# A change to a kernel

A Trainium2 kernel in Tile for eight cores. Each change is traced through the code before it is run; then its result is given, and at the end why.

## The inputs

From the reference program:

~~~python
D_MODEL = 2048
BATCH = 1
SEQ = 256
DEPTH = 1
GDN_HEADS = 8
GDN_HEAD_DIM = 128
GDN_WIDTH = GDN_HEADS * GDN_HEAD_DIM
CONV_WIDTH = 4
GDN_CHUNK = 64
MOBA_HEADS = 8
MOBA_HEAD_DIM = 128
MOBA_WIDTH = MOBA_HEADS * MOBA_HEAD_DIM
MOBA_BLOCK = 256
MOBA_TOPK = 3
MOBA_QCHUNK = 128
NORM_EPS = 1e-6
NEG_INF = -1e30
SPLITS = (3 * GDN_WIDTH, GDN_WIDTH, GDN_HEADS, GDN_HEADS, 3 * MOBA_WIDTH, MOBA_WIDTH, D_MODEL, D_MODEL)
IN_WIDTH = 3 * GDN_WIDTH + GDN_WIDTH + 2 * GDN_HEADS + 3 * MOBA_WIDTH + MOBA_WIDTH + 2 * D_MODEL
kernel_name = "hybrid_gdn_moba_gated_merge"
_drawn_inputs = setup_float32
def setup_float32(seed: int = 0) -> dict:
    key = jax.random.key(0)
    ks = jax.random.split(key, 12)
    f32 = jnp.float32
    x = jax.random.normal(ks[0], (BATCH, SEQ, D_MODEL), f32)
    pre_norm_w = 1.0 + 0.05 * jax.random.normal(ks[1], (DEPTH, D_MODEL), f32)
    w_in = jax.random.normal(ks[2], (DEPTH, D_MODEL, IN_WIDTH), f32) * (D_MODEL ** -0.5)
    conv_w = jax.random.normal(ks[3], (DEPTH, CONV_WIDTH, 3 * GDN_WIDTH), f32) * (CONV_WIDTH ** -0.5)
    a_log = jnp.log(jax.random.uniform(ks[4], (DEPTH, GDN_HEADS), f32, minval=1.0, maxval=16.0))
    dt = jnp.exp(jax.random.uniform(ks[5], (DEPTH, GDN_HEADS), f32, minval=np.log(1e-3), maxval=np.log(1e-1)))
    dt_bias = dt + jnp.log(-jnp.expm1(-dt))
    gdn_norm_w = 1.0 + 0.05 * jax.random.normal(ks[6], (DEPTH, GDN_HEAD_DIM), f32)
    w_branch_a = jax.random.normal(ks[7], (DEPTH, GDN_WIDTH, D_MODEL), f32) * (GDN_WIDTH ** -0.5)
    w_branch_b = jax.random.normal(ks[8], (DEPTH, MOBA_WIDTH, D_MODEL), f32) * (MOBA_WIDTH ** -0.5)
    w_out = jax.random.normal(ks[9], (DEPTH, D_MODEL, D_MODEL), f32) * (D_MODEL ** -0.5)
    post_norm_w = 1.0 + 0.05 * jax.random.normal(ks[10], (DEPTH, D_MODEL), f32)
    return {"x": x, "pre_norm_w": pre_norm_w, "w_in": w_in, "conv_w": conv_w, "a_log": a_log,
            "dt_bias": dt_bias, "gdn_norm_w": gdn_norm_w, "w_branch_a": w_branch_a,
            "w_branch_b": w_branch_b, "w_out": w_out, "post_norm_w": post_norm_w}
def setup_float32(seed=0):
    import zlib
    import numpy as np
    out = dict(_drawn_inputs(seed))
    spreads = {}
    factors = {}
    for name, (base, spread) in spreads.items():
        noise = np.random.default_rng([zlib.crc32(name.encode()), seed]).standard_normal(out[name].shape)
        drawn = base * np.exp(spread * noise) if base else spread * noise
        out[name] = __import__('jax').numpy.asarray(drawn.astype(out[name].dtype))
    for name, factor in factors.items():
        out[name] = (out[name] * factor).astype(out[name].dtype)
    return out
def setup_inputs():
    return {k: jnp.asarray(v).astype(jnp.bfloat16) for k, v in setup_float32(0).items()}
~~~

## The kernel

This version passes the check below.

~~~python
from concourse import mybir
import concourse.bass as bass
from concourse.libnrt import (
    TRN2_NUM_CORES_PER_NODE as NODE,
    PhysicalAddress,
    get_dma_mask_from_physical,
    logical_to_physical_core_id,
)
from concourse.kernels.custom_comms.operand import DstId, remote_transfer
ALU = mybir.AluOpType
ACTF = mybir.ActivationFunctionType
AX = mybir.AxisListType
BF = mybir.dt.bfloat16
F32 = mybir.dt.float32
F16 = mybir.dt.float16
SYNC = mybir.DependencyInfo(mybir.DependencyClass.Sync, mybir.DependencyReason.DATA)
NEG = -1e30
EPS = 1e-6
MESH = ("core_a", "core_b", "hbm")
def input_shard_spec():
    return {
        "w_branch_a": (None, None, MESH),
        "w_branch_b": (None, None, MESH),
        "w_out": (None, None, MESH),
        "post_norm_w": (None, MESH),
        "a_log": (None, MESH),
        "dt_bias": (None, MESH),
    }
def pair_plan(node_id_4):
    phys = [logical_to_physical_core_id(lg, node_id_4, trn_type="TRN2") for lg in range(NODE)]
    out = {}
    for lg, ps in enumerate(phys):
        taken, writes = 0, []
        for pd in phys[lg - lg % 2:lg - lg % 2 + 2]:
            free = get_dma_mask_from_physical(ps, pd) & ~taken
            mine = [e for e in range(16) if free >> e & 1][:8]
            assert len(mine) == 8
            m = sum(1 << e for e in mine)
            taken |= m
            writes.append((pd, m))
        out[ps] = (lg % 2, writes)
    return out
def root_plan(node_id_4):
    phys = [logical_to_physical_core_id(lg, node_id_4, trn_type="TRN2") for lg in range(NODE)]
    out = {}
    for lg, ps in enumerate(phys):
        pd = phys[lg - lg % 8]
        free = get_dma_mask_from_physical(ps, pd)
        mine = [e for e in range(16) if free >> e & 1][:8]
        assert len(mine) == 8
        out[ps] = (lg % 8, pd, sum(1 << e for e in mine))
    return out
def kernel(tc, ins, outs):
    nc = tc.nc
    x = ins["x"][0]
    w_in = ins["w_in"][0].rearrange("(k p) c -> p k c", p=128)
    groups = [list(range(8))]
    pairs = [pair_plan(i) for i in range(2)]
    roots = [root_plan(i) for i in range(2)]
    n_arms = NODE if pairs[0] == pairs[1] and roots[0] == roots[1] else 4 * NODE
    with tc.sbuf_pool(name="sb", bufs=1) as sb, tc.psum_pool(name="ps", bufs=1) as ps, tc.manual_schedule():
        mixer(tc, nc, ins, outs, x, w_in, groups, pairs, roots, n_arms, sb, ps)
def mixer(tc, nc, ins, outs, x, w_in, groups, pairs, roots, n_arms, sb, ps):
    def T(shape, dt, name, **kw):
        return sb.tile(shape, dt, name=name, **kw)
    BUFS = {"tr": 1, "pj": 3, "g": 4}
    def P(shape, tag, name, dt=F32):
        return ps.tile(shape, dt, name=name, tag=tag, bufs=BUFS[tag])
    flying = []
    def load(out, in_, depth=3, eng=nc.sync):
        d = eng.dma_start(out=out, in_=in_)
        if len(flying) >= depth:
            e = flying[-depth]
            tc.add_manual_dep(d.ins, e.ins.name, SYNC, reason="DMA turn")
        flying.append(d)
        return d
    nc.scalar.preload_act_table_set("natural_log_exp_and_others")
    prow = T([16, 128], BF, "prow")
    nc.scalar.dma_start(out=prow[:], in_=ins["pre_norm_w"][0].rearrange("(k p) -> k p", p=128))
    xt = T([128, 2, 2048], BF, "xt")
    xr = x.rearrange("(t p) d -> p t d", p=128)
    def load_x(c, eng):
        load(xt[:, :, c * 512:(c + 1) * 512], xr[:, :, c * 512:(c + 1) * 512], 8, eng)
    load_x(0, nc.sync)
    load_x(1, nc.scalar)
    load_x(2, nc.sync)
    load_x(3, nc.scalar)
    pid = nc.sync.partition_id()
    par = pid % 2
    pc0 = (pid // 2) * 256
    W = {}
    def load_w(name, col, parts, depth=3):
        if name not in W:
            W[name] = T([128, 16, 256], BF, name)
        for q in parts:
            load(W[name][:, 4 * q:4 * q + 4, :], w_in[:, 4 * q:4 * q + 4, bass.ds(col, 256)], depth)
    load_w("w1", pc0 + 1024 + par * 1024, range(4), 8)
    wba = T([128, 16, 16], BF, "wba")
    load(wba[:], w_in[:, :, 4096:4112], 8)
    sc2 = T([1, 2], BF, "sc2")
    nc.sync.dma_start(out=sc2[:, 0:1], in_=ins["a_log"][:, :])
    nc.sync.dma_start(out=sc2[:, 1:2], in_=ins["dt_bias"][:, :])
    load_w("w2", pc0 + par * 3072, range(4), 5)
    load_w("w3", pc0 + 4112 + par * 1024, range(4))
    load_w("w4", pc0 + 4112 + 2048 + par * 1024, range(4))
    load_w("wga", pid * 256 + 8208, range(4))
    wa = T([128, 8, 256], BF, "wa")
    war = ins["w_branch_a"][0].rearrange("(h p) c -> p h c", p=128)
    wb = T([128, 8, 256], BF, "wb")
    wbr = ins["w_branch_b"][0].rearrange("(h p) c -> p h c", p=128)
    load_w("wgb", pid * 256 + 8208 + 2048, range(4))
    for h in range(2):
        load(wa[:, 4 * h:4 * h + 4, :], war[:, 4 * h:4 * h + 4, :])
    for h in range(2):
        load(wb[:, 4 * h:4 * h + 4, :], wbr[:, 4 * h:4 * h + 4, :])
    wo = T([128, 16, 256], BF, "wo")
    wor = ins["w_out"][0].rearrange("(h p) c -> p h c", p=128)
    for h in range(4):
        load(wo[:, h * 4:(h + 1) * 4, :], wor[:, h * 4:(h + 1) * 4, :])
    pnw = T([128, 256], BF, "pnw")
    load(pnw[:], ins["post_norm_w"][:, :].to_broadcast([128, 256]))
    ones_b = T([128, 128], BF, "ones_b")
    nc.gpsimd.memset(ones_b[:], 1.0)
    identb = T([128, 128], BF, "identb")
    nc.gpsimd.affine_select(out=identb[:], in_=ones_b[:], pattern=[[-1, 128]], compare_op=ALU.is_equal,
                            fill=0.0, base=0, channel_multiplier=1)
    ones_f = T([128, 128], F32, "ones_f")
    nc.vector.memset(ones_f[:], 1.0)
    zb = T([128, 128], BF, "zb")
    nc.vector.memset(zb[:], 0.0)
    half_p = T([128, 2], F32, "half_p")
    nc.vector.memset(half_p[:], 0.5)
    half_n = T([128, 2], F32, "half_n")
    nc.vector.memset(half_n[:], -0.5)
    eps2 = T([128, 2], F32, "eps2")
    nc.vector.memset(eps2[:], EPS)
    rows = T([16, 128], BF, "rows")
    nc.vector.memset(rows[:], 0.0)
    rec = [T([128, 2, 260], BF, f"rec{i}") for i in range(4)]
    nc.vector.memset(rec[0][:, :, 0:4], 0.0)
    nc.vector.memset(rec[1][:, :, 0:4], 0.0)
    ev_a = T([128, 8, 256], BF, "ev_a")
    ev_b = T([128, 8, 256], BF, "ev_b")
    ev_m = T([128, 8, 256], BF, "ev_m")
    ev_n = [T([128, 8, 128], BF, f"ev_n{t}") for t in range(2)]
    ev_y = [T([128, 17, 65], F32, f"ev_y{c}") for c in range(2)]
    for e in ev_y:
        nc.vector.memset(e[:, 0:16, :], 0.0)
        nc.vector.memset(e[:, 16:17, :], 4 * EPS)
    pid_v = nc.vector.partition_id()
    warm = P([128, 128], "g", "warm")
    for i in range(19):
        nc.tensor.matmul(warm[:], lhsT=identb[:], rhs=identb[:], start=(i == 0), stop=(i == 18))
    pid_p = nc.gpsimd.partition_id()
    for s in (1, 2, 0):
        nc.gpsimd.dma_start(out=rows[4 * s:4 * s + 4, :],
                            in_=ins["conv_w"][0][:, bass.ds(pid_p * 128 + s * 1024, 128)])
    nc.gpsimd.dma_start(out=rows[12:13, :], in_=ins["gdn_norm_w"][:, :])
    cc_cm = tc.collective(replica_groups=groups, sems=13,
                          shared_outs=[r[:] for r in (*rec, ev_a, ev_b, ev_m, *ev_n, *ev_y)])
    cc = cc_cm.__enter__()
    tri_b = T([128, 128], BF, "tri_b")
    nc.gpsimd.affine_select(out=tri_b[:], in_=ones_b[:], pattern=[[1, 128]], compare_op=ALU.is_ge,
                            fill=0.0, base=0, channel_multiplier=-1)
    m_incl = T([128, 128], BF, "m_incl")
    nc.gpsimd.affine_select(out=m_incl[:], in_=zb[:], pattern=[[-1, 128]], compare_op=ALU.is_ge,
                            fill=NEG, base=0, channel_multiplier=1)
    tri_s = T([128, 128], F32, "tri_s")
    nc.gpsimd.affine_select(out=tri_s[:], in_=ones_f[:], pattern=[[1, 128]], compare_op=ALU.is_gt,
                            fill=0.0, base=0, channel_multiplier=-1)
    bd = T([128, 128], BF, "bd")
    bv = bd[:].rearrange("p (n b) -> p n b", b=16)
    nc.gpsimd.affine_select(out=bv, in_=ones_b[:].rearrange("p (n b) -> p n b", b=16), pattern=[[-16, 8], [0, 16]],
                            compare_op=ALU.is_ge, fill=0.0, base=0, channel_multiplier=1)
    nc.gpsimd.affine_select(out=bv, in_=bv, pattern=[[16, 8], [0, 16]],
                            compare_op=ALU.is_ge, fill=0.0, base=15, channel_multiplier=-1)
    bdc = T([128, 128], BF, "bdc")
    nc.gpsimd.tensor_tensor(bdc[:], ones_b[:], bd[:], ALU.subtract)
    identh = T([128, 128], F16, "identh")
    nc.gpsimd.tensor_copy(identh[:], identb[:])
    pcol = T([128, 16], F32, "pcol")
    ssx = T([128, 3, 2], F32, "ssx")
    junk = T([128, 1024], BF, "junk")
    hT = T([128, 16, 256], BF, "hT")
    def turn(c):
        pt = P([128, 4, 256], "g", f"pt{c}", BF)
        for k in range(4):
            for t in range(2):
                nc.tensor.transpose(pt[:, k, t * 128:(t + 1) * 128],
                                    xt[:, t, (4 * c + k) * 128:(4 * c + k + 1) * 128], identb[:])
        if c == 0:
            ps_r = P([128, 16], "pj", "ps_r", BF)
            nc.tensor.transpose(ps_r[:], prow[:], identb[0:16, 0:16])
            nc.vector.tensor_copy(pcol[:], ps_r[:])
        nc.vector.tensor_tensor(hT[:, 4 * c:4 * c + 4, :], pt[:],
                                pcol[:, 4 * c:4 * c + 4].unsqueeze(2).to_broadcast([128, 4, 256]), ALU.mult)
        if c != 2:
            c0 = min(c, 2)
            for t in range(2):
                nc.scalar.activation(junk[:, 0:(c + 1 - c0) * 512], xt[:, t, c0 * 512:(c + 1) * 512], ACTF.Square,
                                     scale=2048 ** -0.5, accum_out=ssx[:, c0, t:t + 1])
    first = {}
    def sec0(q):
        for j in range(2):
            if j not in first:
                first[j] = P([128, 256], "pj", f"pp0{j}")
            for k in range(4 * q, 4 * q + 4):
                nc.tensor.matmul(first[j][:], lhsT=W["w1"][:, k, j * 128:(j + 1) * 128], rhs=hT[:, k, :],
                                 start=(k == 0), stop=(k == 15))
    turn(0)
    turn(1)
    turn(2)
    turn(3)
    ms = T([128, 2], F32, "ms")
    ms0 = T([128, 2], F32, "ms0")
    nc.gpsimd.tensor_tensor(ms0[:], ssx[:, 0, :], eps2[:], ALU.add)
    ms1 = T([128, 2], F32, "ms1")
    nc.gpsimd.tensor_tensor(ms1[:], ssx[:, 1, :], ms0[:], ALU.add)
    rstd = T([128, 2], F32, "rstd")
    lnm = T([128, 2], F32, "lnm")
    for t in range(2):
        nc.scalar.activation(lnm[:, t:t + 1], ssx[:, 2, t:t + 1], ACTF.Ln, bias=ms1[:, t:t + 1])
    rhl = T([128, 2, 2], BF, "rhl")
    nc.scalar.activation(rhl[:, 0, :], lnm[:], ACTF.Exp, scale=-0.5)
    nc.scalar.activation(rstd[:], lnm[:], ACTF.Exp, scale=-0.5)
    nc.gpsimd.tensor_tensor(rhl[:, 1, :], rstd[:], rhl[:, 0, :], ALU.subtract)
    sec0(0)
    sec0(1)
    sec0(2)
    ps_rb = P([128, 256], "g", "ps_rb")
    for t in range(2):
        for i in range(2):
            nc.tensor.matmul(ps_rb[:, t * 128:(t + 1) * 128], lhsT=rhl[:, i, t:t + 1].to_broadcast([128, 128]),
                             rhs=identb[:], start=(i == 0), stop=(i == 1))
    rbc = T([128, 256], F32, "rbc")
    nc.scalar.copy(rbc[:], ps_rb[:])
    ps_c = P([128, 16], "g", "ps_c", BF)
    nc.tensor.transpose(ps_c[:], rows[:], identb[0:16, 0:16])
    ccol = T([128, 16], F32, "ccol")
    nc.vector.tensor_copy(ccol[:], ps_c[:])
    hw = T([128, 1], F32, "hw")
    nc.vector.tensor_scalar(hw[:], ccol[:, 12:13], 0.5, None, op0=ALU.mult)
    sc2f = T([1, 2], F32, "sc2f")
    nc.vector.tensor_copy(sc2f[:], sc2[:])
    diag = []
    for j in range(4):
        d = T([128, 128], BF, f"dg{j}")
        nc.vector.tensor_scalar(d[:], identb[:], ccol[:, 4 + j:5 + j], None, op0=ALU.mult)
        diag.append(d)
    sec0(3)
    ps_s = P([128, 2], "g", "ps_s")
    nc.tensor.matmul(ps_s[:], lhsT=ones_f[0:1, :], rhs=sc2f[:], start=True, stop=True)
    negA = T([128, 1], F32, "negA")
    nc.scalar.activation(negA[:], ps_s[:, 0:1], ACTF.Exp)
    sec = [T([128, 2, 256], BF, f"sec{i}") for i in range(4)]
    def swap(i):
        for arm in tc.SwitchCoreId([mybir.EngineType.Pool], n=n_arms):
            me, writes = pairs[arm.node_id_4 & 1][arm.pa.phys]
            tr = []
            for j, (dst, mask) in enumerate(writes):
                pa = PhysicalAddress.from_phys(dst)
                tr.append(remote_transfer(dst_ids=[DstId(rid=pa.rid, pnc=pa.pnc)], dma_engine_mask=mask,
                                          remote_sem=cc.sems[i].sem, src=sec[i][:, j, :],
                                          dst=rec[i][:, me, 4:260]))
            cc.remote_dma_fused(tr)
        cc.wait_inc(cc.sems[i], 16, acquire=[rec[i][:]])
    def gather(i, dst, src):
        inc = cc.remote_dma_broadcast_einops(dst[:], src[:], remote_sem=cc.sems[i], repeat="R p f -> S p R f")
        cc.wait_inc(cc.sems[i], inc, acquire=[dst[:]])
    for j in range(2):
        nc.vector.tensor_tensor(sec[0][:, j, :], first[j][:], rbc[:], ALU.mult)
    swap(0)
    tga = T([128, 2, 256], F32, "tga")
    tgb = T([128, 2, 256], F32, "tgb")
    def stream():
        pq = [P([128, 256], "pj", f"pp1{j}") for j in range(2)]
        for k in range(16):
            for j in range(2):
                nc.tensor.matmul(pq[j][:], lhsT=W["w2"][:, k, j * 128:(j + 1) * 128], rhs=hT[:, k, :],
                                 start=(k == 0), stop=(k == 15))
                if k == 15:
                    def out(j=j):
                        nc.vector.tensor_tensor(sec[1][:, j, :], pq[j][:], rbc[:], ALU.mult)
                        if j == 1:
                            swap(1)
                    held.append(out)
                yield
        for i, w in ((2, "w3"), (3, "w4")):
            for j in range(2):
                p = P([128, 256], "pj", f"pp{i}{j}")
                for k in range(16):
                    nc.tensor.matmul(p[:], lhsT=W[w][:, k, j * 128:(j + 1) * 128], rhs=hT[:, k, :],
                                     start=(k == 0), stop=(k == 15))
                    if k == 15:
                        nc.vector.tensor_tensor(sec[i][:, j, :], p[:], rbc[:], ALU.mult)
                        if j == 1:
                            swap(i)
                    yield
        for c in range(2):
            p = P([128, 256], "pj", f"pga{c}")
            for k in range(16):
                nc.tensor.matmul(p[:], lhsT=W["wga"][:, k, c * 128:(c + 1) * 128], rhs=hT[:, k, :],
                                 start=(k == 0), stop=(k == 15))
                if k == 15:
                    g = T([128, 256], F32, f"gga{c}")
                    nc.vector.tensor_tensor(g[:], p[:], rbc[:], ALU.mult)
                    nc.scalar.activation(tga[:, c, :], g[:], ACTF.Tanh, scale=0.5)
                yield
        for t, c in ((0, 0), (0, 1), (1, 0), (1, 1)):
            sl = slice(t * 128, (t + 1) * 128)
            if (t, c) != (0, 1):
                p = P([128, 2, 128], "pj", f"pgb{t}{c}")
            for k in range(16):
                nc.tensor.matmul(p[:, c, :], lhsT=W["wgb"][:, k, c * 128:(c + 1) * 128], rhs=hT[:, k, sl],
                                 start=(k == 0), stop=(k == 15))
                if k == 15 and (t, c) != (0, 0):
                    cs = slice(0, 2) if t == 0 else slice(c, c + 1)
                    n = cs.stop - cs.start
                    g = T([128, n, 128], F32, f"ggb{t}{c}")
                    nc.vector.tensor_tensor(g[:], p[:, cs, :], rbc[:, sl].unsqueeze(1).to_broadcast([128, n, 128]),
                                            ALU.mult)
                    nc.scalar.activation(tgb[:, cs, sl], g[:], ACTF.Tanh, scale=0.5)
                yield
    held = []
    left = stream()
    count = [0]
    def fill(n):
        for _ in range(n):
            if next(left, 0) != 0:
                count[0] += 1
    def flush():
        while held:
            held.pop(0)()
    def fill_to(n):
        fill(n - count[0])
    ps_ba = P([128, 2, 16], "g", "ps_ba")
    for t in range(2):
        for k in range(16):
            nc.tensor.matmul(ps_ba[:, t, :], lhsT=hT[:, k, t * 128:(t + 1) * 128], rhs=wba[:, k, :],
                             start=(k == 0), stop=(k == 15))
    dtb = T([128, 1], F32, "dtb")
    nc.vector.tensor_copy(dtb[:], ps_s[:, 1:2])
    ba = T([128, 2, 16], F32, "ba")
    for t in range(2):
        nc.vector.tensor_scalar(ba[:, t, :], ps_ba[:, t, :], rstd[:, t:t + 1], None, op0=ALU.mult)
    zg = T([128, 2], F32, "zg")
    nc.vector.tensor_scalar(zg[:], ba[:, :, bass.ds(pid_v + 8, 1)], dtb[:], None, op0=ALU.add)
    zabs = T([128, 2], F32, "zabs")
    nc.vector.scalar_tensor_tensor(zabs[:], zg[:], -1.0, zg[:], op0=ALU.mult, op1=ALU.min)
    zexp = T([128, 2], F32, "zexp")
    nc.scalar.activation(zexp[:], zabs[:], ACTF.Exp)
    zln = T([128, 2], F32, "zln")
    nc.scalar.activation(zln[:], zexp[:], ACTF.Ln, bias=1.0)
    bcol = T([128, 2], F32, "bcol")
    nc.vector.tensor_copy(bcol[:], ba[:, :, bass.ds(pid_v, 1)])
    zsp = T([128, 2], F32, "zsp")
    nc.vector.scalar_tensor_tensor(zsp[:], zg[:], 0.0, zln[:], op0=ALU.max, op1=ALU.add)
    gcol = T([128, 2], F32, "gcol")
    nc.vector.tensor_scalar(gcol[:], zsp[:], negA[:], -1.0, op0=ALU.mult, op1=ALU.mult)
    ghl = T([128, 2, 2], BF, "ghl")
    nc.vector.tensor_copy(ghl[:, 0, :], gcol[:])
    nc.vector.tensor_tensor(ghl[:, 1, :], gcol[:], ghl[:, 0, :], ALU.subtract)
    tb = T([128, 2], F32, "tb")
    nc.scalar.activation(tb[:], bcol[:], ACTF.Tanh, scale=0.5)
    beta = T([128, 2], F32, "beta")
    nc.vector.tensor_scalar(beta[:], tb[:], 0.5, 0.5, op0=ALU.mult, op1=ALU.add)
    def conv_pool(xp, s, name):
        r = None
        for j in range(4):
            m = T([128, 256], F32, f"cm{j}_{name}")
            nc.gpsimd.tensor_scalar(m[:], xp[:, 1 + j:257 + j], ccol[:, 4 * s + j:4 * s + j + 1], 1.0,
                                    op0=ALU.mult, op1=ALU.mult)
            if r is not None:
                a = T([128, 256], F32, f"ca{j}_{name}")
                nc.gpsimd.tensor_tensor(a[:], r[:], m[:], ALU.add)
                m = a
            r = m
        return r
    def silu2(pc, name):
        th = T([128, 256], F32, f"th_{name}")
        nc.scalar.activation(th[:], pc[:], ACTF.Tanh, scale=0.5)
        o = T([128, 256], BF, f"cs_{name}")
        nc.vector.scalar_tensor_tensor(o[:], th[:], 1.0, pc[:], op0=ALU.add, op1=ALU.mult)
        return o
    fill(14)
    pcv = conv_pool(rec[0][:, 1, :], 2, "v")
    pck = P([128, 256], "g", "pck")
    for j in range(4):
        nc.tensor.matmul(pck[:], lhsT=diag[j][:], rhs=rec[0][:, 0, 1 + j:257 + j], start=(j == 0), stop=(j == 3))
    fill(4)
    kT = silu2(pck, "k")
    sqk = T([128, 256], BF, "sqk")
    nc.scalar.activation(sqk[:], kT[:], ACTF.Square)
    ps_gc = P([128, 2], "g", "ps_gc")
    for i in range(2):
        nc.tensor.matmul(ps_gc[:], lhsT=tri_b[:], rhs=ghl[:, i, :], start=(i == 0), stop=(i == 1))
    gc = T([128, 2], F32, "gc")
    nc.vector.tensor_copy(gc[:], ps_gc[:])
    pd = P([128, 2, 128], "g", "pd")
    for t in range(2):
        for i in range(2):
            nc.tensor.matmul(pd[:, t, :], lhsT=ghl[:, i, t:t + 1].to_broadcast([128, 128]), rhs=tri_b[:],
                             start=(i == 0), stop=(i == 1))
    dm = T([128, 2, 128], F32, "dm")
    for t in range(2):
        nc.vector.tensor_scalar(dm[:, t, :], pd[:, t, :], gc[:, t:t + 1], 0.0, op0=ALU.subtract, op1=ALU.min)
    de = T([128, 2, 128], F32, "de")
    nc.scalar.activation(de[:], dm[:], ACTF.Exp)
    eg1 = T([128, 1], F32, "eg1")
    nc.scalar.activation(eg1[:], gc[:, 1:2], ACTF.Exp)
    egb = T([128, 128], F32, "egb")
    nc.scalar.activation(egb[:], pd[:, 1, :], ACTF.Exp)
    fill(4)
    ps_sk = P([128, 2], "g", "ps_sk")
    for t in range(2):
        nc.tensor.matmul(ps_sk[:, t:t + 1], lhsT=sqk[:, t * 128:(t + 1) * 128], rhs=ones_b[:, 0:1],
                         start=True, stop=True)
    ssk = T([128, 2], F32, "ssk")
    nc.vector.tensor_scalar(ssk[:], ps_sk[:], 4 * EPS, None, op0=ALU.add)
    rk2 = T([128, 2], F32, "rk2")
    nc.vector.reciprocal(rk2[:], ssk[:])
    cc_ = T([128, 2], F32, "cc_")
    nc.vector.tensor_tensor(cc_[:], rk2[:], beta[:], ALU.mult)
    dd = T([128, 2, 2, 128], F32, "dd")
    nc.vector.tensor_tensor(dd[:, :, 0, :], de[:], tri_s[:].unsqueeze(1).to_broadcast([128, 2, 128]), ALU.mult)
    nk = T([128, 2], F32, "nk")
    nc.gpsimd.tensor_tensor(nk[:], ssk[:], half_p[:], ALU.pow)
    LT = T([128, 2, 128], F16, "LT")
    pg = [P([128, 128], "g", f"pg{t}") for t in range(2)]
    for t in range(2):
        nc.tensor.matmul(pg[t][:], lhsT=kT[:, t * 128:(t + 1) * 128], rhs=kT[:, t * 128:(t + 1) * 128],
                         start=True, stop=True)
        nc.vector.scalar_tensor_tensor(LT[:, t, :], pg[t][:], cc_[:, t:t + 1], dd[:, t, 0, :],
                                       op0=ALU.mult, op1=ALU.mult)
    nc.gpsimd.tensor_tensor(dd[:, :, 1, :], de[:], tri_b[:].unsqueeze(1).to_broadcast([128, 2, 128]), ALU.mult)
    fill(12)
    def bc2(m):
        return m[:].unsqueeze(1).to_broadcast([128, 2, 128])
    pl = P([128, 2, 128], "tr", "pl", F16)
    for t in range(2):
        nc.tensor.transpose(pl[:, t, :], LT[:, t, :], identh[:])
    p1T = T([128, 2, 128], F16, "p1T")
    nc.vector.tensor_tensor(p1T[:], LT[:], bc2(bd), ALU.mult)
    p1 = T([128, 2, 128], F16, "p1")
    nc.vector.tensor_tensor(p1[:], pl[:], bc2(bd), ALU.mult)
    flush()
    tt0 = T([128, 2, 128], F16, "tt0")
    nN = T([128, 2, 128], F16, "nN")
    fill(8)
    cur = [(p1[:, t, :], p1T[:, t, :]) for t in range(2)]
    tt = [tt0[:, t, :] for t in range(2)]
    rhs = [T([128, 128], BF, "rhs0"), T([128, 256], BF, "rhs1")]
    kd0 = T([128, 128], BF, "kd0")
    nkh = T([128, 2], F32, "nkh")
    def power(step):
        nxt = list(cur)
        if step < 3:
            n = 2 if step < 2 else 1
            for t in range(2):
                a, aT = cur[t]
                pp = P([128, 2, 128], "g", f"pw{step}{t}")
                nc.tensor.matmul(pp[:, 0, :], lhsT=aT, rhs=a, start=True, stop=True)
                if n == 2:
                    nc.tensor.matmul(pp[:, 1, :], lhsT=a, rhs=aT, start=True, stop=True)
                o = T([128, 2, 128], F16, f"po{step}{t}")
                nc.scalar.copy(o[:, 0:n, :], pp[:, 0:n, :])
                nxt[t] = (o[:, 0, :], o[:, 1, :])
        if step > 0:
            for t in range(2):
                pp = P([128, 128], "g", f"tw{step}{t}")
                nc.tensor.matmul(pp[:], lhsT=cur[t][0], rhs=tt[t], start=True, stop=True)
                o = T([128, 128], F16, f"to{step}{t}")
                nc.vector.tensor_tensor(o[:], pp[:], tt[t], ALU.add)
                tt[t] = o[:]
        cur[:] = nxt
    power(0)
    nc.vector.tensor_tensor(tt0[:], bc2(identh), p1T[:], ALU.subtract)
    nc.vector.tensor_tensor(nN[:], pl[:], bc2(bdc), ALU.mult)
    pcq = conv_pool(rec[1][:, 0, :], 0, "q")
    fill(5)
    power(1)
    vT = silu2(pcv, "v")
    nc.vector.tensor_scalar(nkh[:], nk[:], 0.5, None, op0=ALU.mult)
    kcd = T([128, 1], F32, "kcd")
    nc.vector.tensor_tensor(kcd[:], de[:, 0, 127:128], cc_[:, 0:1], ALU.mult)
    pk = P([128, 2, 128], "tr", "pk", BF)
    for t in range(2):
        nc.tensor.transpose(pk[:, t, :], kT[:, t * 128:(t + 1) * 128], identb[:])
    nc.scalar.activation(kd0[:], pk[:, 0, :], ACTF.Copy, scale=kcd[:])
    nc.scalar.activation(rhs[1][:, 128:256], pk[:, 1, :], ACTF.Copy, scale=eg1[:])
    fill(6)
    power(2)
    fill(4)
    pv = P([128, 2, 128], "g", "pv", BF)
    for t in range(2):
        nc.tensor.transpose(pv[:, t, :], vT[:, t * 128:(t + 1) * 128], identb[:])
    for t in range(2):
        nc.scalar.activation(rhs[t][:, 0:128], pv[:, t, :], ACTF.Copy, scale=nkh[:, t:t + 1])
    fill(4)
    power(3)
    fill(7)
    xs, ys = [], []
    for t in range(2):
        px = P([128, 2, 128], "g", f"px{t}")
        nc.tensor.matmul(px[:, 0, :], lhsT=tt[t], rhs=nN[:, t, :], start=True, stop=True)
        nc.tensor.matmul(px[:, 1, :], lhsT=nN[:, t, :], rhs=tt[t], start=True, stop=True)
        xn = T([128, 2, 128], F16, f"xn{t}")
        nc.scalar.activation(xn[:], px[:], ACTF.Copy, scale=-1.0)
        xs.append(xn)
    for t in range(2):
        n = 128 * (t + 1)
        py0 = P([128, n], "g", f"py0{t}")
        nc.tensor.matmul(py0[:], lhsT=tt[t], rhs=rhs[t][:], start=True, stop=True)
        y0 = T([128, n], BF, f"y0{t}")
        nc.scalar.copy(y0[:], py0[:])
        ys.append(y0)
    def apply(name, t, mT, y):
        n = 128 * (t + 1)
        p = P([128, n], "g", f"pa_{name}{t}")
        nc.tensor.matmul(p[:], lhsT=mT, rhs=y[:], start=True, stop=True)
        o = T([128, n], BF, f"{name}{t}")
        nc.vector.tensor_tensor(o[:], p[:], y[:], ALU.add)
        return o
    qT = silu2(pcq, "q")
    fill(4)
    x2 = []
    for t in range(2):
        xn = xs[t]
        p2 = P([128, 2, 128], "g", f"p2{t}")
        nc.tensor.matmul(p2[:, 0, :], lhsT=xn[:, 1, :], rhs=xn[:, 0, :], start=True, stop=True)
        nc.tensor.matmul(p2[:, 1, :], lhsT=xn[:, 0, :], rhs=xn[:, 1, :], start=True, stop=True)
        o = T([128, 2, 128], F16, f"x2{t}")
        nc.scalar.copy(o[:], p2[:])
        x2.append(o)
    ys = [apply("y1", t, xs[t][:, 1, :], ys[t]) for t in range(2)]
    sqq = T([128, 256], BF, "sqq")
    nc.scalar.activation(sqq[:], qT[:], ACTF.Square)
    fill(6)
    x4 = []
    for t in range(2):
        p4 = P([128, 128], "g", f"p4{t}")
        nc.tensor.matmul(p4[:], lhsT=x2[t][:, 0, :], rhs=x2[t][:, 1, :], start=True, stop=True)
        o = T([128, 128], F16, f"x4{t}")
        nc.scalar.copy(o[:], p4[:])
        x4.append(o)
    fill(3)
    ys = [apply("y2", t, x2[t][:, 1, :], ys[t]) for t in range(2)]
    qg1 = T([128, 128], F32, "qg1")
    nc.gpsimd.tensor_tensor(qg1[:], qT[:, 128:256], egb[:], ALU.mult)
    zc = rec[1][:, 1, 4:260]
    tz = T([128, 256], F32, "tz")
    nc.scalar.activation(tz[:], zc, ACTF.Tanh, scale=0.5)
    zw = T([128, 256], F32, "zw")
    nc.scalar.activation(zw[:], zc, ACTF.Copy, scale=hw[:])
    gzb = T([128, 256], BF, "gzb")
    nc.vector.scalar_tensor_tensor(gzb[:], tz[:], 1.0, zw[:], op0=ALU.add, op1=ALU.mult)
    ps_sq = P([128, 2], "tr", "ps_sq")
    for t in range(2):
        nc.tensor.matmul(ps_sq[:, t:t + 1], lhsT=sqq[:, t * 128:(t + 1) * 128], rhs=ones_b[:, 0:1],
                         start=True, stop=True)
    eq = T([128, 2], F32, "eq")
    nc.vector.tensor_scalar(eq[:], ps_sq[:], 4 * EPS, EPS * 128, op0=ALU.add, op1=ALU.mult)
    fill(6)
    us = []
    for t in range(2):
        n = 128 * (t + 1)
        p = P([128, n], "g", f"pa_u{t}")
        nc.tensor.matmul(p[:], lhsT=x4[t][:], rhs=ys[t][:], start=True, stop=True)
        o = T([128, n], BF, f"uu{t}")
        nc.vector.tensor_tensor(o[:], p[:], ys[t][:], ALU.add)
        us.append(o)
    u0, uw1 = us
    AT = T([128, 2, 128], BF, "AT")
    for t in range(2):
        pa = P([128, 128], "g", f"pa{t}")
        nc.tensor.matmul(pa[:], lhsT=kT[:, t * 128:(t + 1) * 128], rhs=qT[:, t * 128:(t + 1) * 128],
                         start=True, stop=True)
        nc.vector.scalar_tensor_tensor(AT[:, t, :], pa[:], cc_[:, t:t + 1], dd[:, t, 1, :],
                                       op0=ALU.mult, op1=ALU.mult)
    fill(8)
    pS = P([128, 128], "g", "pS")
    nc.tensor.matmul(pS[:], lhsT=kd0[:], rhs=u0[:], start=True, stop=True)
    S1 = T([128, 128], BF, "S1")
    nc.scalar.copy(S1[:], pS[:])
    ss_o = T([128, 2], F32, "ss_o")
    po = [P([128, 128], "g", f"po_{t}") for t in range(2)]
    nc.tensor.matmul(po[0][:], lhsT=AT[:, 0, :], rhs=u0[:], start=True, stop=True)
    nc.scalar.activation(junk[:, 0:128], po[0][:], ACTF.Square, accum_out=ss_o[:, 0:1])
    pgz = P([128, 2, 128], "tr", "pgz", BF)
    for t in range(2):
        nc.tensor.transpose(pgz[:, t, :], gzb[:, t * 128:(t + 1) * 128], identb[:])
    gzt = T([128, 2, 128], BF, "gzt")
    nc.scalar.copy(gzt[:], pgz[:])
    fill(2)
    pm = P([128, 128], "g", "pm")
    nc.tensor.matmul(pm[:], lhsT=uw1[:, 128:256], rhs=AT[:, 1, :], start=True, stop=True)
    pT1 = T([128, 128], BF, "pT1")
    nc.vector.tensor_tensor(pT1[:], qg1[:], pm[:], ALU.subtract)
    fill(7)
    nc.tensor.matmul(po[1][:], lhsT=AT[:, 1, :], rhs=uw1[:, 0:128], start=True, stop=False)
    nc.tensor.matmul(po[1][:], lhsT=pT1[:], rhs=S1[:], start=False, stop=True)
    nc.scalar.activation(junk[:, 0:128], po[1][:], ACTF.Square, accum_out=ss_o[:, 1:2])
    mo_ = T([128, 2], F32, "mo_")
    nc.vector.scalar_tensor_tensor(mo_[:], ss_o[:], 1.0 / 128, eq[:], op0=ALU.mult, op1=ALU.add)
    ro = T([128, 2], F32, "ro")
    nc.gpsimd.tensor_tensor(ro[:], mo_[:], half_n[:], ALU.pow)
    mq = rec[2][:, 0, 4:260]
    mk = rec[2][:, 1, 4:260]
    scale = 128 ** -0.5
    pqs = []
    for t in range(2):
        n = 128 * (t + 1)
        pq = P([128, n], "g", f"pq{t}")
        for c in range(t + 1):
            nc.tensor.matmul(pq[:, c * 128:(c + 1) * 128], lhsT=mq[:, t * 128:(t + 1) * 128],
                             rhs=mk[:, c * 128:(c + 1) * 128], start=True, stop=(c < t))
        nc.tensor.matmul(pq[:, t * 128:n], lhsT=identb[:], rhs=m_incl[:], start=False, stop=True)
        pqs.append(pq)
    pr = []
    for t in range(2):
        n = 128 * (t + 1)
        pq = pqs[t]
        mx = T([128, 1], F32, f"mx{t}")
        nc.vector.reduce_max(mx[:], pq[:], axis=AX.X)
        nmx = T([128, 1], F32, f"nmx{t}")
        nc.vector.tensor_scalar(nmx[:], mx[:], -scale, None, op0=ALU.mult)
        pe = T([128, n], F32, f"pe{t}")
        sm = T([128, 1], F32, f"sm{t}")
        nc.scalar.activation(pe[:], pq[:], ACTF.Exp, bias=nmx[:], scale=scale, accum_out=sm[:])
        pr.append((pe, sm))
    fill(14)
    oa = T([128, 2, 128], BF, "oa")
    for t in range(2):
        nc.vector.scalar_tensor_tensor(oa[:, t, :], po[t][:], ro[:, t:t + 1], gzt[:, t, :],
                                       op0=ALU.mult, op1=ALU.mult)
    pbs = []
    for t in range(2):
        pe, sm = pr[t]
        rs = T([128, 1], F32, f"rs{t}")
        nc.vector.reciprocal(rs[:], sm[:])
        pb = T([128, 128 * (t + 1)], BF, f"pb{t}")
        nc.vector.tensor_scalar(pb[:], pe[:], rs[:], None, op0=ALU.mult)
        pbs.append(pb)
    mz = rec[3][:, 1, 4:260]
    tmz = T([128, 256], F32, "tmz")
    nc.scalar.activation(tmz[:], mz, ACTF.Tanh, scale=0.5)
    tmz2 = T([128, 256], F32, "tmz2")
    nc.vector.tensor_scalar(tmz2[:], tmz[:], 0.5, 0.5, op0=ALU.mult, op1=ALU.add)
    sz = T([128, 256], F32, "sz")
    nc.gpsimd.tensor_tensor(sz[:], tmz2[:], mz, ALU.mult)
    pmv = P([128, 2, 128], "g", "pmv", BF)
    for t in range(2):
        nc.tensor.transpose(pmv[:, t, :], rec[3][:, 0, 4 + t * 128:132 + t * 128], identb[:])
    poT = P([128, 256], "tr", "poT", BF)
    for t in range(2):
        nc.tensor.transpose(poT[:, t * 128:(t + 1) * 128], oa[:, t, :], identb[:])
    oaT = T([128, 256], BF, "oaT")
    nc.scalar.copy(oaT[:], poT[:])
    gather(5, ev_a, oaT)
    mv = T([128, 2, 128], BF, "mv")
    nc.scalar.copy(mv[:], pmv[:])
    fill(6)
    ppt = P([128, 3, 128], "tr", "ppt", BF)
    nc.tensor.transpose(ppt[:, 0, :], pbs[0][:], identb[:])
    nc.tensor.transpose(ppt[:, 1, :], pbs[1][:, 0:128], identb[:])
    nc.tensor.transpose(ppt[:, 2, :], pbs[1][:, 128:256], identb[:])
    pts = T([128, 3, 128], BF, "pts")
    nc.scalar.copy(pts[:], ppt[:])
    fill(4)
    fill(9)
    pob = P([128, 256], "g", "pob")
    nc.tensor.matmul(pob[:, 0:128], lhsT=mv[:, 0, :], rhs=pts[:, 0, :], start=True, stop=True)
    nc.tensor.matmul(pob[:, 128:256], lhsT=mv[:, 0, :], rhs=pts[:, 1, :], start=True, stop=False)
    nc.tensor.matmul(pob[:, 128:256], lhsT=mv[:, 1, :], rhs=pts[:, 2, :], start=False, stop=True)
    obT = T([128, 256], BF, "obT")
    nc.vector.tensor_tensor(obT[:], pob[:], sz[:], ALU.mult)
    gather(4, ev_b, obT)
    fill_to(160)
    fa = T([128, 2, 256], F32, "fa")
    for c in range(2):
        pa_ = P([128, 256], "g", f"pua{c}")
        for h in range(8):
            nc.tensor.matmul(pa_[:], lhsT=wa[:, h, c * 128:(c + 1) * 128], rhs=ev_a[:, h, :],
                             start=(h == 0), stop=(h == 7))
        nc.vector.scalar_tensor_tensor(fa[:, c, :], tga[:, c, :], 1.0, pa_[:], op0=ALU.add, op1=ALU.mult)
    def merge(slot, dst, t, cs):
        sl = slice(t * 128, (t + 1) * 128)
        n = cs.stop - cs.start
        pb_ = P([128, n, 128], "g", f"pub{slot}")
        for c in range(n):
            for h in range(8):
                nc.tensor.matmul(pb_[:, c, :], lhsT=wb[:, h, (cs.start + c) * 128:(cs.start + c + 1) * 128],
                                 rhs=ev_b[:, h, sl], start=(h == 0), stop=(h == 7))
        f = T([128, n, 128], F32, f"fb{slot}")
        nc.vector.scalar_tensor_tensor(f[:], tgb[:, cs, sl], 1.0, pb_[:], op0=ALU.add, op1=ALU.mult)
        mT = T([128, n * 128], BF, f"mT{slot}")
        nc.vector.tensor_tensor(mT[:].rearrange("p (c i) -> p c i", c=n), fa[:, cs, sl], f[:], ALU.add)
        gather(slot, dst, mT)
    merge(6, ev_m, 0, slice(0, 2))
    fill_to(176)
    merge(7, ev_n[0], 1, slice(0, 1))
    fill_to(192)
    merge(10, ev_n[1], 1, slice(1, 2))
    nc.scalar.preload_act_table_set("sqrt_and_others")
    yb = [T([128, 2, 65], F32, f"yb{t}") for t in range(2)]
    def out_mm(p, t, c, cols):
        for r in range(8):
            m = ev_m[:, r, c * 128:(c + 1) * 128] if t == 0 else ev_n[c][:, r, :]
            nc.tensor.matmul(p[:], lhsT=m, rhs=wo[:, 2 * r + c, cols],
                             start=(c == 0 and r == 0), stop=(c == 1 and r == 7))
    def out_part(p, t, h):
        nc.scalar.activation(junk[:, h * 128:(h + 1) * 128], p[:], ACTF.Square, scale=2048 ** -0.5,
                             accum_out=yb[t][:, h, 64:65])
        nc.vector.tensor_tensor(yb[t][:, h, 0:64].bitcast(BF), p[:], pnw[:, h * 128:(h + 1) * 128], ALU.mult)
    for t in range(2):
        for h in range(2):
            p = P([128, 128], "g", f"py{t}{h}")
            for c in range(2):
                out_mm(p, t, c, slice(h * 128, (h + 1) * 128))
            out_part(p, t, h)
    for arm in tc.SwitchCoreId([mybir.EngineType.Pool], n=n_arms):
        me, dst, mask = roots[arm.node_id_4 & 1][arm.pa.phys]
        pa = PhysicalAddress.from_phys(dst)
        for t in range(2):
            for h in range(2):
                sem = cc.sems[(8, 9, 11, 12)[2 * t + h]]
                cc.remote_dma_fused([remote_transfer(
                    dst_ids=[DstId(rid=pa.rid, pnc=pa.pnc)], dma_engine_mask=mask, remote_sem=sem.sem,
                    src=yb[t][:, h:h + 1, :], dst=ev_y[t][:, 2 * me + h:2 * me + h + 1, :])])
                if me == 0:
                    cc.wait_inc(sem, 64, acquire=[ev_y[t][:]])
    out_r = outs[0][0].rearrange("(t p) d -> p t d", p=128)
    pf = {}
    for t in range(2):
        for c in (2, 3):
            pf[t, c] = P([128, 512], "pj" if (t, c) == (1, 3) else "g" if c == 2 or t == 1 else "tr", f"pf{t}{c}")
            nc.tensor.matmul(pf[t, c][:], lhsT=identb[:], rhs=xt[:, t, c * 512:(c + 1) * 512],
                             start=True, stop=False)
    ry = [T([128, 1], F32, f"ry{t}") for t in range(2)]
    dgy = [T([128, 128], BF, f"dgy{t}") for t in range(2)]
    ot = [T([128, 2048], BF, f"ot{t}") for t in range(2)]
    def sum_y(t):
        sy = T([128, 1], F32, f"sy{t}")
        nc.vector.tensor_reduce(sy[:], ev_y[t][:, :, 64:65].rearrange("p a b -> p (a b)"),
                                axis=AX.X, op=ALU.add)
        return sy
    def root_y(t, sy):
        qy = T([128, 1], F32, f"qy{t}")
        nc.scalar.activation(qy[:], sy[:], ACTF.Sqrt)
        nc.vector.reciprocal(ry[t][:], qy[:])
        nc.vector.tensor_scalar(dgy[t][:], identb[:], ry[t][:], None, op0=ALU.mult)
    def four(ap):
        return ap.rearrange("p (a b) -> p a b", a=4)
    def y_of(t, c):
        return ev_y[t][:, 4 * c:4 * c + 4, 0:64].bitcast(BF)
    def by_dve(t, c):
        nc.vector.scalar_tensor_tensor(four(ot[t][:, c * 512:(c + 1) * 512]), y_of(t, c), ry[t][:],
                                       four(xt[:, t, c * 512:(c + 1) * 512]), op0=ALU.mult, op1=ALU.add)
    def by_pool(t, c):
        tmp = T([128, 512], F32, f"tmp{t}{c}")
        nc.gpsimd.tensor_scalar(four(tmp[:]), y_of(t, c), ry[t][:], 1.0, op0=ALU.mult, op1=ALU.mult)
        nc.gpsimd.tensor_tensor(ot[t][:, c * 512:(c + 1) * 512], tmp[:], xt[:, t, c * 512:(c + 1) * 512], ALU.add)
    def pe_part(t, c):
        nc.tensor.matmul(four(pf[t, c][:]), lhsT=dgy[t][:], rhs=y_of(t, c), start=False, stop=True)
    def act_part(t, c):
        nc.scalar.copy(ot[t][:, c * 512:(c + 1) * 512], pf[t, c][:])
    def store(t, c, n=1, eng=nc.sync):
        eng.dma_start(out=out_r[:, t, c * 512:(c + n) * 512], in_=ot[t][:, c * 512:(c + n) * 512])
    sy0 = sum_y(0)
    root_y(0, sy0)
    pe_part(0, 2)
    pe_part(0, 3)
    by_dve(0, 0)
    by_pool(0, 1)
    act_part(0, 2)
    sy1 = sum_y(1)
    root_y(1, sy1)
    act_part(0, 3)
    store(0, 0)
    store(0, 2, 2)
    pe_part(1, 2)
    pe_part(1, 3)
    by_dve(1, 0)
    act_part(1, 2)
    store(0, 1)
    store(1, 0)
    store(1, 2)
    by_dve(1, 1)
    act_part(1, 3)
    store(1, 1)
    store(1, 3, 1, nc.scalar)
    cc_cm.__exit__(None, None, None)
~~~

## The check

Each version is built for the chip and then run in the instruction-level simulator with its race detector on. The run must end, and the outputs must be finite and agree with the reference within bounds. A version can fail by a data race, a semaphore race, a deadlock, NaN or inf, wrong values, a read of memory that it has not written, or a refusal by the build. The simulator fills memory that was never written with NaN and refuses most reads of bytes that still belong to an earlier tile. Tile gives a tile its slot at its first write; tiles of one tag take their slots in the order in which the code first writes them, while other ready work may be reordered; a deadlock over slots is found when the kernel is built.

## Change 1, to the kernel above

~~~diff
--- before.py
+++ after.py
@@ -227,21 +227,19 @@
     sec0(0)
     sec0(1)
     sec0(2)
-    ps_rb = P([128, 256], "g", "ps_rb")
-    for t in range(2):
-        for i in range(2):
-            nc.tensor.matmul(ps_rb[:, t * 128:(t + 1) * 128], lhsT=rhl[:, i, t:t + 1].to_broadcast([128, 128]),
-                             rhs=identb[:], start=(i == 0), stop=(i == 1))
-    rbc = T([128, 256], F32, "rbc")
-    nc.scalar.copy(rbc[:], ps_rb[:])
     ps_c = P([128, 16], "g", "ps_c", BF)
     nc.tensor.transpose(ps_c[:], rows[:], identb[0:16, 0:16])
     ccol = T([128, 16], F32, "ccol")
     nc.vector.tensor_copy(ccol[:], ps_c[:])
     hw = T([128, 1], F32, "hw")
     nc.vector.tensor_scalar(hw[:], ccol[:, 12:13], 0.5, None, op0=ALU.mult)
-    sc2f = T([1, 2], F32, "sc2f")
-    nc.vector.tensor_copy(sc2f[:], sc2[:])
+    ps_rb = P([128, 256], "g", "ps_rb")
+    for t in range(2):
+        for i in range(2):
+            nc.tensor.matmul(ps_rb[:, t * 128:(t + 1) * 128], lhsT=rhl[:, i, t:t + 1].to_broadcast([128, 128]),
+                             rhs=identb[:], start=(i == 0), stop=(i == 1))
+    rbc = T([128, 256], F32, "rbc")
+    nc.scalar.copy(rbc[:], ps_rb[:])
     diag = []
     for j in range(4):
         d = T([128, 128], BF, f"dg{j}")
@@ -249,7 +247,7 @@
         diag.append(d)
     sec0(3)
     ps_s = P([128, 2], "g", "ps_s")
-    nc.tensor.matmul(ps_s[:], lhsT=ones_f[0:1, :], rhs=sc2f[:], start=True, stop=True)
+    nc.tensor.matmul(ps_s[:], lhsT=ones_b[0:1, :], rhs=sc2[:], start=True, stop=True)
     negA = T([128, 1], F32, "negA")
     nc.scalar.activation(negA[:], ps_s[:, 0:1], ACTF.Exp)
     sec = [T([128, 2, 256], BF, f"sec{i}") for i in range(4)]
@@ -345,25 +343,22 @@
         nc.vector.tensor_scalar(ba[:, t, :], ps_ba[:, t, :], rstd[:, t:t + 1], None, op0=ALU.mult)
     zg = T([128, 2], F32, "zg")
     nc.vector.tensor_scalar(zg[:], ba[:, :, bass.ds(pid_v + 8, 1)], dtb[:], None, op0=ALU.add)
-    zabs = T([128, 2], F32, "zabs")
-    nc.vector.scalar_tensor_tensor(zabs[:], zg[:], -1.0, zg[:], op0=ALU.mult, op1=ALU.min)
-    zexp = T([128, 2], F32, "zexp")
-    nc.scalar.activation(zexp[:], zabs[:], ACTF.Exp)
-    zln = T([128, 2], F32, "zln")
+    zz = T([128, 4], F32, "zz")
+    nc.vector.scalar_tensor_tensor(zz[:, 0:2], zg[:], -1.0, zg[:], op0=ALU.mult, op1=ALU.min)
+    nc.vector.tensor_scalar(zz[:, 2:4], ba[:, :, bass.ds(pid_v, 1)].rearrange("p a b -> p (a b)"), -1.0, None,
+                            op0=ALU.mult)
+    zexp = T([128, 4], F32, "zexp")
+    nc.scalar.activation(zexp[:], zz[:], ACTF.Exp)
+    zln = T([128, 4], F32, "zln")
     nc.scalar.activation(zln[:], zexp[:], ACTF.Ln, bias=1.0)
-    bcol = T([128, 2], F32, "bcol")
-    nc.vector.tensor_copy(bcol[:], ba[:, :, bass.ds(pid_v, 1)])
     zsp = T([128, 2], F32, "zsp")
-    nc.vector.scalar_tensor_tensor(zsp[:], zg[:], 0.0, zln[:], op0=ALU.max, op1=ALU.add)
+    nc.vector.scalar_tensor_tensor(zsp[:], zg[:], 0.0, zln[:, 0:2], op0=ALU.max, op1=ALU.add)
     gcol = T([128, 2], F32, "gcol")
     nc.vector.tensor_scalar(gcol[:], zsp[:], negA[:], -1.0, op0=ALU.mult, op1=ALU.mult)
     ghl = T([128, 2, 2], BF, "ghl")
     nc.vector.tensor_copy(ghl[:, 0, :], gcol[:])
     nc.vector.tensor_tensor(ghl[:, 1, :], gcol[:], ghl[:, 0, :], ALU.subtract)
-    tb = T([128, 2], F32, "tb")
-    nc.scalar.activation(tb[:], bcol[:], ACTF.Tanh, scale=0.5)
     beta = T([128, 2], F32, "beta")
-    nc.vector.tensor_scalar(beta[:], tb[:], 0.5, 0.5, op0=ALU.mult, op1=ALU.add)
     def conv_pool(xp, s, name):
         r = None
         for j in range(4):
@@ -382,15 +377,23 @@
         o = T([128, 256], BF, f"cs_{name}")
         nc.vector.scalar_tensor_tensor(o[:], th[:], 1.0, pc[:], op0=ALU.add, op1=ALU.mult)
         return o
-    fill(14)
     pcv = conv_pool(rec[0][:, 1, :], 2, "v")
+    fill(5)
     pck = P([128, 256], "g", "pck")
     for j in range(4):
         nc.tensor.matmul(pck[:], lhsT=diag[j][:], rhs=rec[0][:, 0, 1 + j:257 + j], start=(j == 0), stop=(j == 3))
-    fill(4)
-    kT = silu2(pck, "k")
+    ek = T([128, 256], F32, "ek")
+    nc.scalar.activation(ek[:], pck[:], ACTF.Exp, scale=-1.0)
+    lk = T([128, 256], F32, "lk")
+    nc.scalar.activation(lk[:], ek[:], ACTF.Ln, bias=1.0)
+    sk = T([128, 256], F32, "sk")
+    nc.scalar.activation(sk[:], lk[:], ACTF.Exp, scale=-1.0)
+    nc.scalar.activation(beta[:], zln[:, 2:4], ACTF.Exp, scale=-1.0)
+    kT = T([128, 256], BF, "kT")
+    nc.vector.tensor_tensor(kT[:], sk[:], pck[:], ALU.mult)
     sqk = T([128, 256], BF, "sqk")
     nc.scalar.activation(sqk[:], kT[:], ACTF.Square)
+    fill(9)
     ps_gc = P([128, 2], "g", "ps_gc")
     for i in range(2):
         nc.tensor.matmul(ps_gc[:], lhsT=tri_b[:], rhs=ghl[:, i, :], start=(i == 0), stop=(i == 1))
@@ -410,13 +413,14 @@
     nc.scalar.activation(eg1[:], gc[:, 1:2], ACTF.Exp)
     egb = T([128, 128], F32, "egb")
     nc.scalar.activation(egb[:], pd[:, 1, :], ACTF.Exp)
-    fill(4)
+    nc.scalar.preload_act_table_set("exp_and_others")
+    fill(5)
     ps_sk = P([128, 2], "g", "ps_sk")
     for t in range(2):
         nc.tensor.matmul(ps_sk[:, t:t + 1], lhsT=sqk[:, t * 128:(t + 1) * 128], rhs=ones_b[:, 0:1],
                          start=True, stop=True)
     ssk = T([128, 2], F32, "ssk")
-    nc.vector.tensor_scalar(ssk[:], ps_sk[:], 4 * EPS, None, op0=ALU.add)
+    nc.vector.tensor_scalar(ssk[:], ps_sk[:], EPS, None, op0=ALU.add)
     rk2 = T([128, 2], F32, "rk2")
     nc.vector.reciprocal(rk2[:], ssk[:])
     cc_ = T([128, 2], F32, "cc_")
@@ -433,7 +437,7 @@
         nc.vector.scalar_tensor_tensor(LT[:, t, :], pg[t][:], cc_[:, t:t + 1], dd[:, t, 0, :],
                                        op0=ALU.mult, op1=ALU.mult)
     nc.gpsimd.tensor_tensor(dd[:, :, 1, :], de[:], tri_b[:].unsqueeze(1).to_broadcast([128, 2, 128]), ALU.mult)
-    fill(12)
+    fill(8)
     def bc2(m):
         return m[:].unsqueeze(1).to_broadcast([128, 2, 128])
     pl = P([128, 2, 128], "tr", "pl", F16)
@@ -443,10 +447,10 @@
     nc.vector.tensor_tensor(p1T[:], LT[:], bc2(bd), ALU.mult)
     p1 = T([128, 2, 128], F16, "p1")
     nc.vector.tensor_tensor(p1[:], pl[:], bc2(bd), ALU.mult)
+    fill_to(32)
     flush()
     tt0 = T([128, 2, 128], F16, "tt0")
     nN = T([128, 2, 128], F16, "nN")
-    fill(8)
     cur = [(p1[:, t, :], p1T[:, t, :]) for t in range(2)]
     tt = [tt0[:, t, :] for t in range(2)]
     rhs = [T([128, 128], BF, "rhs0"), T([128, 256], BF, "rhs1")]
@@ -477,9 +481,12 @@
     nc.vector.tensor_tensor(tt0[:], bc2(identh), p1T[:], ALU.subtract)
     nc.vector.tensor_tensor(nN[:], pl[:], bc2(bdc), ALU.mult)
     pcq = conv_pool(rec[1][:, 0, :], 0, "q")
+    th_v = T([128, 256], F32, "th_v")
+    nc.scalar.activation(th_v[:], pcv[:], ACTF.Tanh, scale=0.5)
     fill(5)
     power(1)
-    vT = silu2(pcv, "v")
+    vT = T([128, 256], BF, "vT")
+    nc.vector.scalar_tensor_tensor(vT[:], th_v[:], 1.0, pcv[:], op0=ALU.add, op1=ALU.mult)
     nc.vector.tensor_scalar(nkh[:], nk[:], 0.5, None, op0=ALU.mult)
     kcd = T([128, 1], F32, "kcd")
     nc.vector.tensor_tensor(kcd[:], de[:, 0, 127:128], cc_[:, 0:1], ALU.mult)
@@ -489,14 +496,13 @@
     nc.scalar.activation(kd0[:], pk[:, 0, :], ACTF.Copy, scale=kcd[:])
     nc.scalar.activation(rhs[1][:, 128:256], pk[:, 1, :], ACTF.Copy, scale=eg1[:])
     fill(6)
+    pv = P([128, 2, 128], "tr", "pv", BF)
+    for t in range(2):
+        nc.tensor.transpose(pv[:, t, :], vT[:, t * 128:(t + 1) * 128], identb[:])
     power(2)
-    fill(4)
-    pv = P([128, 2, 128], "g", "pv", BF)
-    for t in range(2):
-        nc.tensor.transpose(pv[:, t, :], vT[:, t * 128:(t + 1) * 128], identb[:])
     for t in range(2):
         nc.scalar.activation(rhs[t][:, 0:128], pv[:, t, :], ACTF.Copy, scale=nkh[:, t:t + 1])
-    fill(4)
+    fill(6)
     power(3)
     fill(7)
     xs, ys = [], []
@@ -677,12 +683,14 @@
     gather(4, ev_b, obT)
     fill_to(160)
     fa = T([128, 2, 256], F32, "fa")
-    for c in range(2):
-        pa_ = P([128, 256], "g", f"pua{c}")
-        for h in range(8):
-            nc.tensor.matmul(pa_[:], lhsT=wa[:, h, c * 128:(c + 1) * 128], rhs=ev_a[:, h, :],
-                             start=(h == 0), stop=(h == 7))
-        nc.vector.scalar_tensor_tensor(fa[:, c, :], tga[:, c, :], 1.0, pa_[:], op0=ALU.add, op1=ALU.mult)
+    def branch_a(t):
+        sl = slice(t * 128, (t + 1) * 128)
+        pa_ = P([128, 2, 128], "g", f"pua{t}")
+        for c in range(2):
+            for h in range(8):
+                nc.tensor.matmul(pa_[:, c, :], lhsT=wa[:, h, c * 128:(c + 1) * 128], rhs=ev_a[:, h, sl],
+                                 start=(h == 0), stop=(h == 7))
+        nc.vector.scalar_tensor_tensor(fa[:, :, sl], tga[:, :, sl], 1.0, pa_[:], op0=ALU.add, op1=ALU.mult)
     def merge(slot, dst, t, cs):
         sl = slice(t * 128, (t + 1) * 128)
         n = cs.stop - cs.start
@@ -696,7 +704,9 @@
         mT = T([128, n * 128], BF, f"mT{slot}")
         nc.vector.tensor_tensor(mT[:].rearrange("p (c i) -> p c i", c=n), fa[:, cs, sl], f[:], ALU.add)
         gather(slot, dst, mT)
+    branch_a(0)
     merge(6, ev_m, 0, slice(0, 2))
+    branch_a(1)
     fill_to(176)
     merge(7, ev_n[0], 1, slice(0, 1))
     fill_to(192)
@@ -748,7 +758,7 @@
         qy = T([128, 1], F32, f"qy{t}")
         nc.scalar.activation(qy[:], sy[:], ACTF.Sqrt)
         nc.vector.reciprocal(ry[t][:], qy[:])
-        nc.vector.tensor_scalar(dgy[t][:], identb[:], ry[t][:], None, op0=ALU.mult)
+        nc.scalar.activation(dgy[t][:], identb[:], ACTF.Copy, scale=ry[t][:])
     def four(ap):
         return ap.rearrange("p (a b) -> p a b", a=4)
     def y_of(t, c):
@@ -771,13 +781,14 @@
     pe_part(0, 2)
     pe_part(0, 3)
     by_dve(0, 0)
+    store(0, 0)
     by_pool(0, 1)
     act_part(0, 2)
+    store(0, 2)
     sy1 = sum_y(1)
     root_y(1, sy1)
     act_part(0, 3)
-    store(0, 0)
-    store(0, 2, 2)
+    store(0, 3)
     pe_part(1, 2)
     pe_part(1, 3)
     by_dve(1, 0)
~~~

### Trace

1. Hunks in order.
   - ps_c, ccol and hw move ahead of ps_rb and rbc, both tag "g"; sc2f goes.
   - ps_s takes `lhsT=ones_b[0:1, :], rhs=sc2[:]`.
   - The gate chain becomes zz/zexp/zln [128,4]; bcol and tb go; beta is declared but written later.
   - fill(14) goes and fill(5) follows the v convolution; kT is built from Exp, Ln, Exp in ek, lk, sk; beta is written by ACT; fill(9) follows sqk.
   - exp_and_others is preloaded; the ssk constant drops from 4*EPS to EPS.
   - fill(12) becomes fill(8); fill_to(32) precedes flush; the later fill(8) goes.
   - th_v and vT are written out; pv moves from "g" to "tr" and ahead of power(2).
   - fa is built per t by branch_a; dgy moves to ACT; the (0,2,2) store splits and stores move earlier.

2. ps_s operands. ones_b is bf16, memset on Pool, and both operands start at partition 0 with K=1. sc2 is filled by two DMAs, `sc2[:, 0:1]` and `sc2[:, 1:2]`, before the matmul. A bf16 value times 1.0 into fp32 equals the old product. The name sc2f has no other reader in the printed code.

3. Tag "g" after the move. First writes run warm, pt0 to pt3, ps_c, ps_rb, ps_s, ps_ba, pck, ps_gc, pd, ps_sk, pg0, pg1, pw00. With four slots, pck replaces ps_c (read by ccol), ps_gc replaces ps_rb (read by rbc), pd replaces ps_s (read by negA and dtb), ps_sk replaces ps_ba (read by ba), and pg0 replaces pck, whose last reader is the kT multiply. Each reader is written before the replacing tile. pw00 replaces pd, read by dm, de's source, and egb, all earlier. No slot cycle here.

4. Gate arithmetic. zz[:, 0:2] = min(-z, z) = -|z|; zz[:, 2:4] = -b. zln[:, 0:2] = ln(1+e^-|z|), and zsp adds max(z,0): softplus as before. beta = exp(-ln(1+e^-b)) = sigmoid(b), against the old 0.5*tanh(b/2)+0.5, the same function. `nc.scalar.activation(beta[:], zln[:, 2:4], ...)` stands ahead of cc_, the first reader.

5. Would the builder refuse `ba[:, :, bass.ds(pid_v, 1)].rearrange("p a b -> p (a b)")`, with strides 16 and 1? The count of b is 1, so the merged pattern is one dim of step 16, count 2. The kernel's own `ev_y[t][:, :, 64:65].rearrange("p a b -> p (a b)")` merges step 65 with a size-1 dim, so the merge itself is expressible. The difference is the register offset; a merge of later dims leaves an offset alone. How the builder carries that offset through is not printed, so a small doubt remains.

6. kT scale. Old kT was (tanh(x/2)+1)*x = 2 silu(x); new kT is x times sigmoid(x) = silu(x), half. Then ssk is a quarter, and EPS in place of 4*EPS keeps the ratio exact.
   LT = kT·kT·beta/ssk is unchanged. nk = sqrt(ssk) halves, so rhs v columns halve; rhs k columns halve through kT; u0 and uw1 halve. kd0 and AT carry kT/ssk and double. pS, po and pm are products of one halved and one doubled factor, so unchanged. qT still comes from silu2, so its 4*EPS in eq still fits.

7. Range. pck is a four-tap sum of roughly unit size, so e^-pck is finite; Ln of 1+e is at least zero; sk lies between 0 and 1. No infinity arises. kT reads one PSUM operand (pck) and one SBUF operand, within the PSUM page's limit of one PSUM input on VectorE. ek's ACT read of the pck bank and kT's DVE read are ordered through ek, lk, sk.

8. Activation tables. The Trainium skill says natural_log_exp_and_others holds exp and ln, and exp_and_others holds exp and tanh. Every Ln (lnm, zln, lk) stands before the preload. Tanh first appears at th_v, after it; the stream's tga tanh needs yield 112 or later. No Ln follows.

9. Fill counts. Counts are 5, 14, 19, 27, then fill_to(32) adds 5. The w2 loop yields 32 times; the j=0 closure is appended before yield 31 and j=1 before yield 32, so at 32 held has two entries. flush runs both, and the second issues swap(1). conv_pool on rec[1] follows, with swap(1)'s Pool wait ahead of it. DVE meets the sec[1] writes after p1; their matmuls already stand earlier on PE. No cycle.

10. Later counts: 37, 43, 49, 56, 60, 66, 69, 75, 83, 85, 92, 106, 112, 116, 125, then 160. swap(2) is issued at 64, inside the step to 66; rec[2] is first read after 92. swap(3) is issued at 96, inside fill(14) to 106; rec[3] is first read after that. tga finishes at 128 and tgb's t=0 half at 160, both by fill_to(160). So every reader still follows its writer in the code.
    Does the shifted Pool order block? swap(2) now precedes qg1 and swap(3) follows ro; each send needs only sec from PE and DVE work already written, and all cores run the same order.

11. Tag "pj", three slots: ps_r, pp00, pp01, pp10, pp11, pp20 and on. pp10 replaces ps_r, read by pcol; pp11 replaces pp00, read by sec[0]. pp20 now comes after flush. pp30 replaces pp11, read in flush. Fine.

12. Tag "tr", one slot: pl, pk, pv, ps_sq and on. pl's last reader is nN, before pk. pk's readers kd0 and `rhs[1][:, 128:256]` are on ACT, written before the pv transposes. kd0 needs kcd on DVE, which follows power(1)'s DVE adds, whose matmuls precede pk on PE. vT is before kcd on DVE. PE waits at pv on ACT and DVE, neither of which needs power(2). pv's ACT reads follow power(2)'s copies, and ps_sq comes much later. No deadlock. pv is bf16 with unit step and even runs, so the transpose pairs land correctly.

13. th_v reads pcv, whose Pool chain was issued long before; names th_v, vT, kT, ek, lk, sk, zz are each created once, since silu2 now runs only for "q". SBUF growth is about 2 KiB, small.

14. branch_a. pua is [128,2,128] fp32, 1 KiB, one bank. c=0 closes its group before c=1 starts; the c=1 start clears bits, not data, as the PSUM page states. fa[:, :, 0:128] is written before merge(6) reads it; fa[:, :, 128:256] before merges 7 and 10. "g" order pua0, pub6, pua1, pub7, pub10 has each reader next to its tile.

15. Tail. `nc.scalar.activation(dgy[t][:], identb[:], ACTF.Copy, scale=ry[t][:])` reads an fp32 [128,1] scale written by the DVE reciprocal, itself after ACT's Sqrt. ACT runs qy0, dgy0, act_part(0,2), qy1, dgy1, act_part(0,3); PE's pe_parts need only dgy from ACT. Copy is a filler in every set. Stores cover (0,0),(0,2),(0,3),(0,1),(1,0),(1,2),(1,1),(1,3): eight quarters, each after its ot writer.

16. Weighing. No fault was followed to a failure. The riskiest new access is pv in the single "tr" slot, closed by `nc.scalar.activation(rhs[1][:, 128:256], pk[:, 1, :], ...)` standing before the transposes; the remaining doubt is the rearranged register-offset view of ba. A pass is forecast.

Verdict before the run: it passes the check (chance of passing: 86 in 100).

### Result

The version passed the check.

## Why change 1 passed

A near version read memory that it had not written, or went out of bounds:

~~~text
concourse.bass_interp.WorkerFailure: Worker process crashed during simulation: 1 (exit code 1), 2 (exit code 1), 3 (exit code 1), 4 (exit code 1), 5 (exit code 1), 6 (exit code 1)
Worker 1 raised RuntimeError: Attempt to read data for sbuf tensor rec1_177 (id: 29) accessed memory that's partially uninitialized
(The other workers' errors are in this exception's `raised`, and on stderr.)
~~~

From that version to this one:

~~~diff
--- before.py
+++ after.py
@@ -448,8 +448,8 @@
     p1 = T([128, 2, 128], F16, "p1")
     nc.vector.tensor_tensor(p1[:], pl[:], bc2(bd), ALU.mult)
+    fill_to(32)
     flush()
     tt0 = T([128, 2, 128], F16, "tt0")
     nN = T([128, 2, 128], F16, "nN")
-    fill(8)
     cur = [(p1[:, t, :], p1T[:, t, :]) for t in range(2)]
     tt = [tt0[:, t, :] for t in range(2)]
~~~

The easiest place to break is the queue of delayed closures. `stream()` does not write `sec[1]` or call `swap(1)` itself. At k == 15 it appends `out` to `held`, and the only printed call that runs `held` is the single `flush()`. The code settles this rule: a closure appended after that call never runs.

The w2 loop appends the j=0 closure before yield 31 and the j=1 closure before yield 32. This change cuts the earlier fills to 5 + 9 + 5 + 8 = 27, so `fill_to(32)` ahead of `flush()` draws the last five. Both closures then run, and `swap(1)` is issued before `pcq = conv_pool(rec[1][:, 0, :], 0, "q")`.

The near version flushed at 27 with `held` empty, and its `fill(8)` came after, reaching 35. Both closures were appended too late. So `sec[1]` was never written and `rec[1]` never received; only `nc.vector.memset(rec[1][:, :, 0:4], 0.0)` had touched it. The message fits: `rec1_177` is "partially uninitialized". It does not name the reader, which is likely that convolution.

The kernel before the change filled 14 + 4 + 4 + 12 = 34 before its `flush()`, which protected it.

On a chip. No chip run of this version is shown, and a pass in the simulator leaves that open.

The trace in hindsight. Step 9 decided it: it counted 27, then 32, and placed both appends ahead of `flush()`. One phrase in it is false: there is no Pool wait for the count in `swap(1)`, since `cc.wait_inc` by default executes nothing and holds no engine; the convolution's own reads of `rec[1]`, named in `acquire=`, wait for the count. The order it concludes still holds. Step 16 ranked pv as the riskiest access, while the near version shows the flush count was the narrow place, though step 9 had already closed it. Step 5 left open how the builder carries the register offset through the rearranged view of `ba`, and rested on unseen builder behaviour; the pass settles that for build and simulator.

To carry over. When a change moves or resizes fills around a generator that appends delayed work, recount the yields up to the one flush and check that the last append comes before it.
